# A change to a kernel

A Trainium2 kernel in raw Bass. Each change is traced through the code before it is run; then its result is given, and at the end why.

## The inputs

From the reference program:

~~~python
D_MODEL = 1024
BATCH = 1
SEQ = 512
DEPTH = 1
MEM_LEN = 256
RMS_EPS = 1e-6
RW_HEADS = 8
RW_HEAD_DIM = 64
RW_WIDTH = RW_HEADS * RW_HEAD_DIM
DECAY_LORA = 64
AAA_LORA = 64
LNX_EPS = 64e-5
L2_EPS = 1e-12
SW_HEADS = 8
SW_KV_HEADS = 2
SW_GROUP = SW_HEADS // SW_KV_HEADS
SW_HEAD_DIM = 64
SW_WIDTH = SW_HEADS * SW_HEAD_DIM
SW_KV_WIDTH = SW_KV_HEADS * SW_HEAD_DIM
WINDOW = 128
BLOCK = 128
ROPE_THETA = 10000.0
NEG_INF = -1e30
X_HEADS = 4
X_HEAD_DIM = 128
X_WIDTH = X_HEADS * X_HEAD_DIM
N_BRANCHES = 3
IN_SPLITS = (RW_WIDTH, RW_WIDTH, RW_WIDTH, DECAY_LORA, AAA_LORA, RW_WIDTH,
             SW_WIDTH, SW_KV_WIDTH, SW_KV_WIDTH, SW_WIDTH,
             X_WIDTH, X_WIDTH,
             N_BRANCHES * D_MODEL)
IN_WIDTH = sum(IN_SPLITS)
N_MEM = 256
A_HEADS = 8
HEAD_DIM = 64
A_WIDTH = A_HEADS * HEAD_DIM
IDX_HEADS = 4
IDX_DIM = 64
TOPK_MAX = 256
Q_BLOCK = 128
B_GROUPS = 8
B_WIDTH = D_MODEL - A_WIDTH
CONV_B_WIDTH = 31
MIX_WIDTH = A_WIDTH + B_WIDTH
D_FF = 2816
def setup_inputs(seed=0):
    out = dict(first_inputs(seed))
    for name, value in second_inputs(seed + 1).items():
        if name != "x":
            out[name + "_2"] = value
    return out
def setup_inputs(seed=0):
    import zlib
    import numpy as np
    out = dict(_drawn_inputs(seed))
    spreads = {}
    factors = {'mem_norm_g': 8.0,
     'w2': 3.443,
     'a0': 2.819,
     'k_k': 3.345,
     'lnx_g': 2.698,
     'lnx_b': 8.0,
     'q_norm_g': 8.0,
     'k_norm_g': 8.0,
     'sinks': 8.0,
     'xq_norm_g': 8.0,
     'xk_norm_g': 8.0,
     'norm_mix_g_2': 3.431,
     'conv_b_b_2': 3.574,
     'ln_b_g_2': 5.698,
     'ln_b_b_2': 7.142,
     'norm_cross_g_2': 8.0,
     'norm_mem_g_2': 8.0,
     'norm_ffn_g_2': 3.988,
     'ffn_conv_b_2': 6.032,
     'norm_final_g_2': 2.952}
    for name, (base, spread) in spreads.items():
        noise = np.random.default_rng([zlib.crc32(name.encode()), seed]).standard_normal(out[name].shape)
        drawn = base * np.exp(spread * noise) if base else spread * noise
        out[name] = __import__('jax').numpy.asarray(drawn.astype(out[name].dtype))
    for name, factor in factors.items():
        out[name] = (out[name] * factor).astype(out[name].dtype)
    return out
~~~

## The kernel

This version passes the check below. Parts that the changes do not touch are left out, as marked.

~~~python
import math
from contextlib import ExitStack
import numpy as np
import concourse.bass as bass
from concourse import mybir
P = 128
T = 512
NT = T // P
D = 1024
KD = D // P
M = 256
HD = 64
C = 64
# ... lines 14 to 73 left out
    after = np.where(col > row, MASKED, 0.0)
# ... lines 75 to 80 left out
        self.sem, self.n = sem, 0
    def inc(self, ins):
        ins.then_inc(self.sem, 1)
        self.n += 1
def build(nc, xt, memt, mem2t, weights, cols_d, cst_d, wa2_d, pos_d, pos2_d, out_d):
# ... lines 86 to 90 left out
    ADD, SUB, MUL, MAX, MIN = ALU.add, ALU.subtract, ALU.mult, ALU.max, ALU.min
    with ExitStack() as ctx:
        def sb(name, shape, dt=f32):
            return ctx.enter_context(nc.sbuf_tensor(name, shape, dt))
        def signal(name):
            return Signal(ctx.enter_context(nc.semaphore(name)))
# ... lines 97 to 107 left out
        arena = sb("arena", [P, ARENA])
# ... lines 109 to 121 left out
        kk, bb = take(4, T), take(4, T)
# ... lines 123 to 141 left out
        bT, kT, vT = take(T), take(T), take(T)
        aT = take(8, P)
        RB = take(8, P)
        RK = tmp[:, 1:4:2, :]
        AK = take(8, C)
        WU = take(8, P)
        pair_of_chunks = WU.rearrange("p a b -> p (a b)")
        AB, XX = (pair_of_chunks[:, i * 8 * C:(i + 1) * 8 * C].rearrange("p (a b) -> p a b", a=8) for i in range(2))
        XT, YT = take(8, C), take(8, C)
        ML = take(2, 8, C)
# ... lines 152 to 166 left out
        vwi = take(NT, 68)
# ... lines 168 to 199 left out
        def set_sums(name, n):
            if name == "front sets":
                at = (v, r)[n % 2]
            elif name == "gates":
                at = gate_sums
            elif name == "gates a":
                at = (bb, kk)[n % 2]
            else:
                at = wsum8[:, n % 2]
            return [at[:, i, :] for i in range(4)]
        bank = [ctx.enter_context(nc.psum_tensor(f"bank{i}", [P, T], f32)) for i in range(2)]
# ... lines 211 to 213 left out
        bank += [vpair[:, 0, :], vpair[:, 1, :], apair[:, 0, :], apair[:, 1, :], opair[:, 0, :], opair[:, 1, :]]
        def col(name, i=0, n=1, of=cols):
            o, m = COLS[name]
            assert i + n <= m
            return of[:, o + i:o + i + n]
        def con(name, i=0, n=P):
            o, m = CST[name]
            return cst[:, o + i * n:o + (i + 1) * n]
        def tok(t, n=P):
            return slice(t * n, (t + 1) * n)
        panel_in = [signal(f"panel_in{s}") for s in range(RING)]
        x_in = [signal(f"x_in{i}") for i in range(4)]
        cst_in, cols_in, wa2_in, pos_in, pos2_in, mem_in, mem2_in, out_done = (signal(n) for n in (
            "cst_in", "cols_in", "wa2_in", "pos_in", "pos2_in", "mem_in", "mem2_in", "out_done"))
        dense_done = signal("dense_done")
        dense_act, dense_dve = signal("dense_read_by_act"), signal("dense_read_by_dve")
        v_done, v_read = signal("vbank_done"), signal("vbank_read")
        a_done, a_read = signal("abank_done"), signal("abank_read")
        o_done, o_read = signal("obank_done"), signal("obank_read")
        act_chain, dve_chain, pool_chain = signal("act_chain"), signal("dve_chain"), signal("pool_chain")
        halves, trig_ready = signal("halves"), signal("trig_ready")
        square_ready, total_ready = signal("square_ready"), signal("total_ready")
        sq_ready, rinv_ready, norm_applied = signal("sq_ready"), signal("rinv_ready"), signal("norm_applied")
        raw_ready, raw_used = signal("raw_ready"), signal("raw_used")
        lora_ready, decay_ready, exps_ready, head_done, rk_ready = (signal(n) for n in (
            "lora_ready", "decay_ready", "exps_ready", "head_done", "rk_ready"))
        th_ready, silu_done = signal("th_ready"), signal("silu_done")
        rope_done = signal("rope_done")
# ... lines 242 to 248 stand in the diff
        block1_done, glu_ready, glu_used, u_ready = (signal(n) for n in ("block1_done", "glu_ready", "glu_used", "u_ready"))
        rel_ready, rel_used = signal("rel_ready"), signal("rel_used")
        tap_ready, tap_added, squares_ready = signal("tap_ready"), signal("tap_added"), signal("conv_squares_ready")
        conv_ready, mix_ready, conv_th = signal("conv_ready"), signal("mix_ready"), signal("conv_th")
        ffn_g, ffn_c, ffn_th, ffn_prod = (signal(n) for n in ("ffn_g", "ffn_c", "ffn_th", "ffn_prod"))
        x_final, x_scaled, scale_ready, h_final = (signal(n) for n in ("x_final", "x_scaled_by_pool", "scale_ready", "h_final"))
        part_done, wsum_ready, h_t_ready, prod_t_ready = (signal(n) for n in (
            "part_done", "weight_sums_ready", "h_sums_ready", "prod_sums_ready"))
        operand_ready, sum_done, sum_read, qc_ready = (signal(n) for n in (
            "operand_sums_ready", "square_sum_done", "square_sum_read", "qc_ready"))
        down_used, x_added, p1_copied = signal("down_used"), signal("x_added"), signal("p1_copied")
        mem_early_in = signal("mem_early_in")
        gate_summed, gate_th = signal("gate_summed"), signal("gate_th")
        t_ready, c_read, gates_th = signal("h_operand_sums_ready"), signal("set_c_bank_read"), signal("gates_th")
        p1_sbuf = tmp[:, 2, HT:T]
        den_ready = signal("den_ready")
        sin_ready, decay_th, u_zero = (signal(n) for n in ("sin_ready", "decay_th", "u_zero"))
        ones_in = signal("ones_in")
        h_ready, h_used = signal("h_ready"), signal("h_used")
# ... lines 268 to 281 left out
        GATE_SETS = len(GATES)
        GATE_PAIRS = 7 + 2 + 2
# ... lines 284 to 309 left out
        GATED = [("dve", 4), ("dve", 4), ("dve", 4), ("act", 2), ("dve", 4), ("dve", 4)] * GATE_SETS
# ... lines 311 to 339 left out
        CHUNKS = []
        for j in range(4):
            edges = [0, 2, 4, 6, 8, 10, 11] if j % 2 == 0 else [0, 1, 3, 5, 7, 9, 11]
            for a, b in zip(edges, edges[1:]):
                CHUNKS.append((j, a, b, len(source)))
                for tile in (j, j + 4):
                    for k0 in (a, a + HF):
                        source += range(DOWN0 + FF * tile + k0, DOWN0 + FF * tile + k0 + b - a)
        for first in (GLU - 64, OUT2 + 32, OUT2 + 32 + 64):
            at = source.index(first)
# ... lines 350 to 369 left out
        for m, (_, a, b, at) in enumerate(CHUNKS):
            if (at + 4 * (b - a)) % PB == 0:
                last_user[at // PB] = chunk_end(m)
# ... lines 373 to 375 left out
        def fast_banks(name, n):
            g = start[name]
            return [bank[g % 2], bank[(g + 1) % 2], bank[2], bank[3]] if n % 2 == 0 else bank[4:8]
# ... lines 379 to 386 left out
        def plain_banks(name, n):
            if name == "front sets":
                six = [*bank[0:4], *bank[6:8]]
# ... lines 390 to 392 left out
        def fast_banks_of_gates(n):
            g = start["gates a"] + n
            return (bank[g % 2], bank[6], bank[(g + 1) % 2], bank[7]) if n % 2 == 0 else (bank[2], bank[4], bank[3], bank[5])
        def set_banks(n):
            return bank[4:8] if n % 2 == 0 else bank[0:4]
        def halves_of(a):
            return a[:, 0:HT], a[:, HT:T]
        def window_jobs():
            jobs = []
            for b in range(NT):
                k0 = max(b - 1, 0) * P
                nk = (b + 1) * P - k0
                for kv in range(2):
                    for u_ in range(2):
                        rows, pairs = slice(64 * u_, 64 * u_ + 64), slice(2 * kv, 2 * kv + 2)
                        score = [[(memq[rows, 2 * kv + i, tok(b)], skd[rows, kv, k0:k0 + nk])] for i in range(2)]
                        pv = [(lambda o, rows=rows: o[rows, 0:2 * P],
                               [(sv[:, k0 // P + s, kv * HD:kv * HD + HD], lambda pt, s=s: pt[:, 2 * s * P:2 * (s + 1) * P])
                                for s in range(nk // P)])]
                        mask = con("causal", 1) if b == 0 else con("band", 0, 2 * P)
                        head = COLS["sinks"][0] + 4 * kv + u_
                        jobs.append((nk, HD ** -0.5, score, mask, cols[:, head:head + 3:2], pv,
                                     lambda o, rows=rows: o[rows, 0:2 * P].rearrange("p (i t) -> p i t", i=2),
                                     yb[rows, pairs, tok(b)], yb[rows, pairs, tok(b)]))
            return jobs
        def memory_jobs():
            jobs = []
            for hd in range(4):
                for j in range(2):
                    score = [[(xq[:, hd, tok(2 * j + u_)], km[:, hd, :])] for u_ in range(2)]
                    pv = [(lambda o: o[:, 0:2 * P],
                           [(vm[:, s, tok(hd)], lambda pt, s=s: pt[:, 2 * s * P:2 * (s + 1) * P]) for s in range(2)])]
                    dst = yc[:, hd, tok(j, 2 * P)]
                    jobs.append((M, P ** -0.5, score, None, None, pv, lambda o: o[:, 0:2 * P], dst, dst))
            return jobs
        def sparse_jobs():
            jobs = []
            for b in range(NT):
                nk = (b + 1) * P
                mask = con("causal", 1) if b == 0 else sel[:, b - 1, 0:nk]
                n = 2 if b < 2 else 1
                for p0 in range(0, 4, n):
                    for u_ in range(2):
                        rows, pairs = slice(64 * u_, 64 * u_ + 64), slice(p0, p0 + n)
                        score = [[(q2[rows, p0 + i, tok(b)], kd[rows, 0:nk])] for i in range(n)]
                        pv = [(lambda o, rows=rows, n=n: o[rows, 0:n * P],
                               [(vwi[:, s, 0:HD], lambda pt, s=s, n=n: pt[:, n * s * P:n * (s + 1) * P]) for s in range(nk // P)])]
                        jobs.append((nk, HD ** -0.5, score, mask, None, pv,
                                     lambda o, rows=rows, n=n: o[rows, 0:n * P].rearrange("p (i t) -> p i t", i=n),
                                     mix[rows, pairs, tok(b)], None))
            return jobs
        def cross_jobs():
            jobs = []
            for hd in (0, 2, 1, 3):
                for j in range(2):
                    score = [[(qc[:, 2 * hd + c, tok(2 * j + u_)], k2[:, 2 * hd + c, :]) for c in range(2)] for u_ in range(2)]
                    pv = [(lambda o, c=c: o[:, 2 * c * P:2 * (c + 1) * P],
                           [(v2[:, s, tok(2 * hd + c)], lambda pt, s=s: pt[:, 2 * s * P:2 * (s + 1) * P]) for s in range(2)])
                          for c in range(2)]
                    jobs.append((M, (2 * P) ** -0.5, score, None, None, pv,
                                 lambda o: o[:, :].rearrange("p (c t) -> p c t", c=2),
                                 oc[:, 2 * hd:2 * hd + 2, tok(j, 2 * P)], None))
            return jobs
        def paired_with(j, first):
            return j >= first and (j - first) % 2 == 0
        def scored_in(i, n, first):
            return [j for j in (i,) if j < min(n, first)] + [j for j in (i, i + 1) if paired_with(i, first) and j < n]
        def weighed_in(i, n, first):
            return [j for j in (i - 3,) if 0 <= j < first and j < n] + [
                j for j in (i - 4, i - 3) if paired_with(i - 4, first) and j < n]
        def taken_in(i, n, first):
            return [j for j in (i - 4,) if 0 <= j < first and j < n] + [
                j for j in (i - 5, i - 4) if paired_with(i - 5, first) and j < n]
        LAST_HALVES = [(KD - 2, slice(0, HT)), (KD - 1, slice(HT, T)), (KD - 2, slice(HT, T)), (KD - 1, slice(0, HT))]
        SCALED_BY_POOL = (6, 7)
        MEM_ORDER = (4, 5, 6, 7, 0, 1, 2, 3)
        v_of_jobs = []
        P_BEFORE = 8 + 16
        O_BEFORE = P_BEFORE + (2 + 5 + 2) * NT
        KK_AT = 8
        KK_TILES = {9: (0, 1, 2), 10: (3,)}
        TANH_AT = (11, 17, 20, 23)
        KEYS_AT = (13, 18, 21, 24)
        APPLY_AT = (15, 19, 22, 25)
        MIXED = [(lwa, 12)] + [(k[:, i, :], 4 + i) for i in range(4)] + [
            (dst[:, i, :], m + i) for i in range(4) for dst, m in ((r, 0), (v, 8))]
        SPLIT = 18
        POOL_TAPS = TAPS - 1 + SPLIT - 1
        def even_fills(i):
            return 1, 1, 1
        def sparse_fills(i):
# ... lines 484 to 489 stand in the diff
            mm = nc.tensor.matmul
            bufs = {"att": (SP, PT), "sq": kk, "lo": sq}
            def slot(i):
                return bufs["lo"][:, i, :] if i < 4 else bufs["sq"][:, i - 4, :]
            def mean_square(i):
                return bb[:, i, :] if i < 4 else kk[:, 1, :]
            def rinv_square(i):
                return SP[:, i, :] if i < 4 else PT[:, 0, :]
            state = {"block": 0, "group": 0, "v": 0, "a": 0, "o": 0, "sq": 0, "total": 0, "h": 0}
            def weight():
                b = state["block"]
# ... lines 501 to 505 left out
            def dense_bank():
# ... lines 507 to 510 left out
                return bank[g % 2]
# ... lines 512 to 514 left out
            def dense_pairs(srcs, n=T, every=2):
                o = dense_bank()
                for c, src in enumerate(srcs):
                    last = mm(o[:, 0:n], weight(), src, start=c == 0, stop=c == len(srcs) - 1)
# ... lines 519 to 525 left out
            def dense_normed(order=range(KD)):
                o = dense_bank()
                w = [weight() for _ in range(KD)]
                for n, c in enumerate(order):
                    state["h"] += 1
                    pe.wait_ge(h_ready.sem, state["h"])
                    last = mm(o[:, :], w[c], h[:, c, :], start=n == 0, stop=n == KD - 1)
                end_group(last)
            def fast_sets(name, src, first_half, second_half, after_set={}, split=()):
                for n in range(FAST):
# ... lines 536 to 539 left out
                    def product(o, lhs, rhs):
                        for k in range(4):
                            last = mm(o, lhs(k), rhs(k), start=k == 0, stop=k == 3)
                        return last
                    def summed(i):
                        pe.wait_ge(wsum_ready.sem, 4 * s + i + 1)
                        return lambda k: sums[i][:, tok(k)]
# ... lines 547 to 575 left out
            def plain_set(name, n, at={}):
# ... lines 577 to 580 left out
                def product(o, lhs, rhs):
                    for k in range(4):
                        last = mm(o, lhs(k), rhs(k), start=k == 0, stop=k == 3)
                    return last
                def summed(i):
                    pe.wait_ge(wsum_ready.sem, 4 * s + i + 1)
                    return lambda k: sums[i][:, tok(k)]
# ... lines 588 to 717 left out
            def take_bank(kind):
                b0, done, read = rings[kind]
                n = state[kind]
                state[kind] += 1
                if n >= 2:
                    pe.wait_ge(read.sem, n - 1)
                return bank[b0 + n % 2]
            def take_pair(kind):
                _, _, read = rings[kind]
                n = state[kind]
                state[kind] += 2
                if n:
                    pe.wait_ge(read.sem, n)
                return {"v": vpair, "a": apair, "o": opair}[kind]
# ... lines 732 to 748 left out
            def attention(jobs, work=iter(()), fills=even_fills, inject={}, first=99):
# ... lines 750 to 777 left out
                for i in range(n + 3):
# ... lines 779 to 783 left out
                    if 2 <= i <= n + 1:
# ... lines 785 to 794 left out
                        a_done.inc(last)
# ... lines 796 to 802 left out
            def memory_keys(g):
                o = dense_bank()
                for n in range(2):
                    w = [weight() for _ in range(KD)]
                    for i, c in enumerate(MEM_ORDER):
                        if g == 0 and n == 0:
                            next_h()
                        last = mm(o[:, n * M:(n + 1) * M], w[c], memg[:, c, :], start=i == 0, stop=i == KD - 1)
# ... lines 811 to 817 left out
            single("a", con("ones"), mem_squares[:, MEM_ORDER[0], :], M)
# ... lines 819 to 826 left out
            norm_sums(con("ones"), 2, 1, M)
            fill(work)
            norm_sums(con("ones"), 2, 1, M, first=2)
            fill(work, 4 + 7 + 2)
            norm_sums(con("ones"), 2, 1)
            fill(work)
            norm_sums(con("ones"), 2, 1, first=2)
# ... lines 834 to 838 left out
            norm_sums(con("head_ones"), 2, 1)
            finish(work)
            work = dense_tokens_pairs(h, NT)
            fill(work, 2)
            norm_sums(con("head_ones"), 2, 1, first=2)
            fill(work, 4)
            norm_sums(con("head_ones"), 1, 1, first=4)
# ... lines 846 to 849 left out
            def decay_sums(i):
                pe.wait_ge(lora_ready.sem, 1)
                single("a", wa2[0:64, tok(i)], lwa[0:64, :])
                single("a", wa2[64:128, tok(i)], lwa[64:128, :])
            def bonus_sum(i):
                pe.wait_ge(rk_ready.sem, i + 1)
                single("v", con("head_ones"), E[0])
# ... lines 857 to 863 left out
            inject[KK_AT].append(lambda: norm_sums(con("head_ones"), 4, 1))
# ... lines 865 to 870 left out
            n_ml = 0
            pe.wait_ge(head_done.sem, 4)
            heads = [(2 * i + b, i, 64 * b, 4 * b + i) for i in range(4) for b in range(2)]
            for t in range(NT):
                def gram(o, lhs, rhs):
                    last = [None, None]
                    for hd, i, p0, _ in heads:
                        last[hd % 2] = mm(o[:, hd % 2, tok(i)], lhs[p0:p0 + 64, i, tok(t)], rhs[p0:p0 + 64, i, tok(t)],
                                          start=True, stop=True)
                    return last
                def chunk_gram(o, slot_, lhs, rhs):
                    last = [None, None]
                    for hd, i, p0, _ in heads:
                        at = (4 * slot_ + i) * C
                        for c in range(2):
                            cols_ = tok(2 * t + c, C)
                            last[hd % 2] = mm(o[64 * c:64 * c + 64, hd % 2, at:at + C], lhs[p0:p0 + 64, i, cols_],
                                              rhs[p0:p0 + 64, i, cols_], start=True, stop=True)
                    return last
                def crossed_gram(o, lhs, rhs):
                    for hd, i, p0, _ in heads:
                        if hd % 2:
                            for c in range(2):
                                cols_ = tok(2 * t + c, C)
# ... lines 895 to 917 stand in the diff
                        last = nc.tensor.transpose(o[:, tok(i)], src[:, i, tok(t)], con("ident"))
                    a_done.inc(last)
                o = take_pair("v")
                v_done.inc(chunk_gram(o, 0, bb, kk)[0])
                v_done.inc(crossed_gram(o, bb, kk))
                o = take_pair("o")
                for last in gram(o, bb, r):
                    o_done.inc(last)
                if t == 0:
                    pe.wait_ge(o_read.sem, gates_from)
                fill(work, 4)
                o = take_pair("v")
                chunk_gram(o, 0, kk, bb)
                for last in chunk_gram(o, 1, k, kk):
                    v_done.inc(last)
                transposed(kk)
                transposed(v)
# ... lines 935 to 964 stand in the diff
                            v_done.inc(last)
                fill(work, 4)
# ... lines 967 to 973 stand in the diff
                pe.wait_ge(gram_ready.sem, 3 * t + 3)
                o = take_bank("v")
                for hd, i, p0, at in heads:
                    last = mm(o[p0:p0 + 64, tok(i)], WU[:, at, 0:HD], RB[:, at, :], start=True, stop=True)
                v_done.inc(last)
                o = take_bank("v")
                for hd, i, p0, at in heads:
                    ov = o[p0:p0 + 64, tok(i)]
                    mm(ov, WU[:, at, HD:P], RB[:, at, :], start=True, stop=False)
                    last = mm(ov, vT[:, tok(hd, HD)], RK[:, hd % 2, tok(i)], start=False, stop=True)
                v_done.inc(last)
                pe.wait_ge(tm_ready.sem, 4 * (t + 1))
                o = take_pair("o")
                last = [None, None]
                for i in range(4):
                    for c in range(2):
                        cr = slice(64 * c, 64 * c + 64)
                        for hd, _, p0, at in heads[2 * i:2 * i + 2]:
                            last[c] = mm(o[p0:p0 + 64, c, tok(i, HD)], WU[cr, at, 0:HD], bT[cr, tok(hd, HD)], start=True, stop=True)
                for ins in last:
                    o_done.inc(ins)
                o = take_pair("v")
                for i in range(4):
                    for c in range(2):
                        cr = slice(64 * c, 64 * c + 64)
                        for hd, _, p0, at in heads[2 * i:2 * i + 2]:
                            mm(o[p0:p0 + 64, c, tok(i, HD)], bT[cr, tok(hd, HD)], WU[cr, at, HD:P], start=True, stop=False)
                            last[c] = mm(o[p0:p0 + 64, c, tok(i, HD)], kT[cr, tok(hd, HD)], vT[cr, tok(hd, HD)], start=False, stop=True)
                for ins in last:
                    v_done.inc(ins)
                fill(work, 4 if 0 < t < NT - 1 else 8)
                pe.wait_ge(mn_ready.sem, t + 1)
                if t == NT - 1:
                    finish(work)
                    last_fill = plain_sets("gates a", 4)
                    pe.wait_ge(o_read.sem, state["o"])
                for c in range(2):
# ... lines 1011 to 1017 left out
                    o = take_bank("v")
                    for hd in range(8):
                        i, p0 = hd // 2, 64 * (hd % 2)
                        last = mm(o[p0:p0 + 64, i * C:(i + 1) * C], s[p0:p0 + 64, i * HD:(i + 1) * HD],
                                  r[p0:p0 + 64, i, tok(cc, C)], start=True, stop=True)
                    v_done.inc(last)
                    if cc < 7:
                        o = take_bank("v")
                        for hd in range(8):
                            i, p0 = hd // 2, 64 * (hd % 2)
                            last = mm(o[p0:p0 + 64, i * HD:(i + 1) * HD], MT[p0:p0 + 64, c, i * HD:(i + 1) * HD],
                                      s[p0:p0 + 64, i * HD:(i + 1) * HD], start=True, stop=True)
                        v_done.inc(last)
                    if c == 0 and t < NT - 1:
                        fill(work, 4)
            fill(last_fill)
            for i in range(4):
                pe.wait_ge(lnx_ready.sem, 1)
                single("v", con("head_ones"), rwy[:, i, :])
                fill(last_fill)
            fill(last_fill)
            pe.wait_ge(v_read.sem, state["v"])
            fill(last_fill, 2)
            bufs["lo"] = gn_sq
            norm_sums(con("head_ones"), 2, 1)
            fill(last_fill)
            norm_sums(con("head_ones"), 2, 1, first=2)
            bufs["lo"] = sq
            finish(last_fill)
            for j in range(8):
                if j == 0:
                    pe.wait_ge(norm_applied.sem, 2 + 8 + 5 + 4 + 4)
                if j == 2:
                    state["total"] += 1
                    pe.wait_ge(total_ready.sem, state["total"])
                    single("a", con("ones"), mem2_squares[:, 0, :], M)
# ... lines 1054 to 1057 left out
            pe.wait_ge(v_read.sem, state["v"])
            pe.wait_ge(o_read.sem, state["o"])
# ... lines 1060 to 1062 left out
            dense_tokens(h, NT, 68)
            work = stream([hs] * 12)
            pe.wait_ge(dense_dve.sem, reads("dve", start["index"] + 1))
            for i in range(2):
                single("v", con("rot2"), qi[:, i, :])
            fill(work, 2)
            pe.wait_ge(dense_act.sem, reads("act", start["index"] + 2))
            single("v", con("rot2"), kraw)
# ... lines 1071 to 1107 left out
            pe.wait_ge(o_read.sem, state["o"])
            pe.wait_ge(v_read.sem, state["v"])
# ... lines 1110 to 1144 left out
            fast_stage("cross o", oc, lambda: pe.wait_ge(o_read.sem, state["o"] - 2), lambda: pe.wait_ge(o_read.sem, state["o"]))
# ... lines 1146 to 1219 left out
        def _(act):
# ... lines 1221 to 1231 left out
            def do(ins, sig=act_chain):
                sig.inc(ins)
                act.wait_ge(sig.sem, sig.n)
# ... lines 1235 to 1242 left out
            def a_in():
                st["a"] += 1
                act.wait_ge(a_done.sem, st["a"])
# ... lines 1246 to 1297 left out
            def read_through(reading, stage_, pairs):
                while reading["done"] < through(stage_, pairs):
                    if stage_[reading["done"]][0] == "act":
                        reading["todo"].pop(0)()
                    reading["done"] += 1
            def attention(jobs, stage_=(), todo=(), fills=even_fills, before={}, first=99, outputs=False):
# ... lines 1304 to 1306 left out
                reading = {"done": 0, "todo": list(todo)}
                for i in range(n + 3 if outputs else n + 2):
# ... lines 1309 to 1324 left out
                    if i < n:
# ... lines 1326 to 1331 left out
                        if mask is None:
                            act.wait_ge(v_done.sem, v_of[i] + 1)
# ... lines 1334 to 1340 left out
                    if 2 <= i <= n + 1:
# ... lines 1342 to 1344 left out
                        if outputs and i >= 4:
                            act.wait_ge(o_done.sem, o_base + i - 3 + paired_with(i - 4, first))
                        elif st["pt"] > 2:
                            act.wait_ge(o_done.sem, st["pt"] - 2 + (i >= 4 and paired_with(i - 4, first)))
# ... lines 1349 to 1352 left out
                    for j in taken_in(i + 1, n, first) if outputs else ():
                        view, dst = jobs[j][6:8]
                        st["o"] += 1
                        act.wait_ge(o_done.sem, st["o"] + paired_with(j, first))
                        do_at(fn(dst, view(bank[6 + (st["o"] - 1) % 2]), ACT.Copy), o_read, st["o"])
                read_through(reading, stage_, 4 * len(stage_))
            def a_read_inc(n=1):
                act.sem_inc(a_read.sem, n)
                a_read.n += n
            def a_pair():
                st["a"] += 2
                act.wait_ge(a_done.sem, st["a"])
                return apair
# ... lines 1366 to 1390 left out
            def memory_value(n):
                copy_dense(vm[:, :, tok(n)], dense_in()[:, 0:M].rearrange("p (s d) -> p s d", s=2))
# ... lines 1393 to 1426 left out
            copy_dense(sv, dense_in()[:, :].rearrange("p (s d) -> p s d", s=NT))
# ... lines 1428 to 1436 left out
            def decay_tanh(i):
# ... lines 1438 to 1442 left out
                do(fn(E[0], o[:, :], ACT.Tanh, bias=col("w0", i, of=half), scale=0.5), decay_th)
                a_read_inc()
                o = a_in()
                do(fn(E[5], o[:, :], ACT.Tanh, bias=col("a0", i, of=half), scale=0.5), decay_th)
                a_read_inc()
# ... lines 1448 to 1460 left out
                      [lambda n=n: silu_in(ya[:, n]) for n in range(4)], before=before, first=8)
            act.wait_ge(head_done.sem, 4)
            act.wait_ge(silu_done.sem, 12)
            reading = {"done": 0, "todo": [gate] * GATE_SETS}
            act.wait_ge(o_read.sem, 24)
            for t in range(NT):
                read_through(reading, GATED, 2 * GATE_PAIRS * t)
                if t:
                    act.wait_ge(mn_ready.sem, t)
                o = a_in()
                crossed(aT[:, :, 0:HD], o[:, :].rearrange("p (i b d) -> p i b d", i=4, b=2))
# ... lines 1472 to 1484 stand in the diff
                    read_through(reading, GATED, 2 * (GATE_PAIRS * t + 1 + l))
                o = a_pair()
                do(fn(WU.rearrange("p (b i) d -> p b (i d)", b=2), o[:, :, :], ACT.Copy), wu_ready)
                a_read_inc(2)
                read_through(reading, GATED, 2 * (GATE_PAIRS * t + 7))
            read_through(reading, GATED, GATE_PAIRS * GATE_SETS)
            act.wait_ge(lnx_ready.sem, 5)
            bufs["lo"] = gn_sq
            norms([rwy[:, i, :] for i in range(4)], 1, 1.0 / HD, col("eps_lnx"))
            bufs["lo"] = sq
            for n in range(4):
# ... lines 1496 to 1516 left out
            copy_dense(vwi, dense_in()[:, 0:NT * 68].rearrange("p (t d) -> p t d", t=NT))
# ... lines 1518 to 1521 left out
            def glu_value(i):
                do(fn(ga[:, i % 2], dense_in()[:, :], ACT.Copy), glu_ready)
                dense_act_inc()
            def taps(n):
                while n and st["tap"] < TAPS + SPLIT:
# ... lines 1527 to 1531 left out
                    else:
# ... lines 1533 to 1535 left out
                        do(fn(cprod[:, k % 4], u[:, i, w:w + T], ACT.Copy, scale=weight_), tap_ready)
# ... lines 1537 to 1539 left out
            def relus(t):
                nk = (2 + t) * P
                for hd in range(4):
# ... lines 1543 to 1547 left out
                    a_read_inc()
# ... lines 1549 to 1574 left out
            def conv_tanh():
                for i in range(4):
                    act.wait_ge(conv_ready.sem, 3 + 4 + i + 1)
                    do(fn(tmp[:, i], mix[:, 4 + i, :], ACT.Tanh, bias=col("ln_b_b", i, of=half), scale=col("ln_b_g", i, of=half)), conv_th)
            attention(sparse_jobs(), CROSSKV,
                      [lambda n=n: copy_dense(k2[:, n, :], dense_in()[:, 0:M]) for n in range(7)] +
                      [lambda n=n: copy_dense(v2[:, :, tok(n, M)], dense_in()[:, :].rearrange("p (s d) -> p s d", s=2)) for n in range(4)] +
# ... lines 1582 to 1635 left out
        def _(dve):
# ... lines 1637 to 1646 left out
            def do(ins, sig=dve_chain):
                sig.inc(ins)
                dve.wait_ge(sig.sem, sig.n)
            def signal_now(sig):
                dve.sem_inc(sig.sem, 1)
                sig.n += 1
            def tt(out, a, b, op, sig=dve_chain):
                do(V.tensor_tensor(out, a, b, op), sig)
# ... lines 1655 to 1660 left out
            def copy(out, a, sig=dve_chain):
                do(V.tensor_copy(out, a), sig)
            def v_in(later=0):
                st["v"] += 1
                dve.wait_ge(v_done.sem, st["v"] + later)
# ... lines 1666 to 1671 left out
            def read_through(reading, stage_, pairs):
                while reading["done"] < through(stage_, pairs):
                    f = reading["todo"].pop(0)
                    if f is not None:
                        f()
                    reading["done"] += 1
# ... lines 1678 to 1768 left out
            def attention(jobs, stage_=(), todo=(), fills=even_fills, after={}, first=99, outputs=True, later={}):
                n = len(jobs)
                reading = {"done": 0, "todo": list(todo)}
# ... lines 1772 to 1794 left out
                for i in range(n + 4):
# ... lines 1796 to 1816 left out
                    for j in taken_in(i, n, first):
# ... lines 1818 to 1823 left out
                        dve.wait_ge(o_done.sem, st["o"] + paired_with(j, first))
# ... lines 1825 to 1951 left out
            def decay_sums(i):
# ... lines 1953 to 1956 left out
                do(V.tensor_tensor_scan(E[1], con("restart", 0, T), E[0], 0.0, MUL, ADD))
                sums = E[1].rearrange("p (c t) -> p c t", t=C)
                tt(gexp[:, i, 0:7], sums[:, 0:7, C - 1], sums[:, 0:7, C // 2 - 1], SUB)
                tt(gexp[:, i, 0:7], gexp[:, i, 0:7], sums[:, 1:8, C // 2 - 1], ADD)
                tt(E[2].rearrange("p (c t) -> p c t", t=C), sums, sums[:, :, C // 2 - 1:C // 2].broadcast_to([P, T // C, C]), SUB)
                tt(E[3], E[2], E[0], SUB, decay_ready)
            def decay_keys(i):
# ... lines 1964 to 1969 left out
                tt(bb[:, i, :], kk[:, i, :], E[5], MUL)
            def decay_apply(i):
# ... lines 1972 to 1974 left out
                tt(bb[:, i, :], bb[:, i, :], E[4], MUL)
# ... lines 1976 to 1978 left out
                tt(bonus[:, i, :], o[:, :], v[:, i, :], MUL, v_read)
                signal_now(head_done)
# ... lines 1981 to 1996 left out
            def first_quarter():
                a, b = halves_of(dense_in())
                copy(c21, a)
# ... lines 2000 to 2009 left out
            def last_quarter():
                a, _ = halves_of(dense_in())
                tt(c12, c12, a, ADD, dense_dve)
                signal_now(gate_summed)
# ... lines 2014 to 2021 left out
                stt(tmp[:, 2] if n % 2 else partial[j], gate_out[:, i, :], 1.0, o[:, :], ADD, MUL, dense_dve)
                if n % 2:
                    tt(partial[j], partial[j], tmp[:, 2], ADD)
            reading = {"done": 0, "todo": [f for n in range(GATE_SETS) for f in (
                first_quarter, second_quarter, third_quarter, last_quarter,
                lambda n=n: gated(n, 0), lambda n=n: gated(n, 1))]}
            def v_pair():
                st["v"] += 2
                dve.wait_ge(v_done.sem, st["v"])
                return vpair
            def o_pair():
                st["o"] += 2
                dve.wait_ge(o_done.sem, st["o"])
                return opair
            def o_single():
                st["o"] += 1
                dve.wait_ge(o_done.sem, st["o"])
                return bank[6 + (st["o"] - 1) % 2]
            def each_head(name, n, i=0):
                return con(name, i, n).unsqueeze(1).broadcast_to([P, 8, n])
            def by_bank(a):
                return a.rearrange("p (b i) t -> p b i t", b=2)
            def mask_by_bank(name, i=0):
                return con(name, i, C).unsqueeze(1).unsqueeze(1).broadcast_to([P, 2, 4, C])
            def chunk_product(o, slot_):
                return o[:, :, 4 * slot_ * C:4 * (slot_ + 1) * C].rearrange("p b (i t) -> p b i t", i=4)
            masked = tmp[:, 0].rearrange("p (j t) -> p j t", j=8)
            for t in range(NT):
                read_through(reading, GATED, 2 * GATE_PAIRS * t)
                o = v_pair()
                if t:
                    dve.wait_ge(ml_ready.sem, 5 * t)
                tt(by_bank(AB), chunk_product(o, 0), mask_by_bank("strictC"), MUL, gram_ready)
                for b, part in enumerate((o[:, 0, 0:4 * C], o[:, 1, 4 * C:8 * C])):
                    tt(masked[:, 4 * b:4 * b + 4], part.rearrange("p (i t) -> p i t", i=4),
                       con("levelT", 0, C).unsqueeze(1).broadcast_to([P, 4, C]), MUL, v_read)
                if t:
                    dve.wait_ge(wu_ready.sem, t)
                tt(XT, masked, each_head("ident64", C), ADD, xt_ready)
                if t == 0:
                    dve.wait_ge(silu_done.sem, 12)
                    fast_weights("gates", 0, (0, 1))
                o = v_pair()
                tt(by_bank(masked), chunk_product(o, 0), mask_by_bank("level0"), MUL)
                tt(XX, masked, each_head("ident64", C), ADD, xx_ready)
                tt(by_bank(AK), chunk_product(o, 1), mask_by_bank("strictC"), MUL, gram_ready)
                signal_now(v_read)
                signal_now(v_read)
                o = o_pair()
                tt(RB, o.rearrange("p b (i t) -> p (b i) t", i=4), each_head("inclT", P), MUL, o_read)
                signal_now(o_read)
                if t == 0:
# ... lines 2074 to 2087 stand in the diff
                        tt(RK.rearrange("p b (i t) -> p b i t", i=4), o.rearrange("p b (i t) -> p b i t", i=4),
# ... lines 2089 to 2095 stand in the diff
                tt(rs, rs, o.rearrange("p (i t) -> p i t", i=4), ADD, v_read)
                o = v_in()
                copy(rwy[:, :, tok(t)], o.rearrange("p (i t) -> p i t", i=4), v_read)
                o = o_pair()
                tt(MT.rearrange("p c (i d) -> p c i d", i=4), o[:, :, 0:4 * HD].rearrange("p c (i d) -> p c i d", i=4),
                   con("ident64", 0, HD).unsqueeze(1).unsqueeze(1).broadcast_to([P, 2, 4, HD]), ADD, o_read)
                signal_now(o_read)
                o = v_pair()
                copy(NN, o[:, :, 0:4 * HD], v_read)
                signal_now(v_read)
                signal_now(mn_ready)
                read_through(reading, GATED, 2 * GATE_PAIRS * t + (20 if t == NT - 1 else 18))
                for c in range(2):
                    cc = 2 * t + c
                    src = NN[:, c]
                    if cc:
                        o = v_in()
                        ys = rwy[:, :, tok(cc, C)]
                        tt(ys, ys, o[:, 0:4 * C].rearrange("p (i t) -> p i t", i=4), ADD, v_read)
                        if cc < 7:
                            o = v_in()
                            tt(tmp[:, 2, 0:4 * HD], o[:, 0:4 * HD], NN[:, c], ADD, v_read)
                            src = tmp[:, 2, 0:4 * HD]
                    if cc < 7:
                        tt(St[:, (cc + 1) % 2].rearrange("p (i d) -> p i d", i=4), src.rearrange("p (i d) -> p i d", i=4),
                           gexp[:, :, cc:cc + 1].broadcast_to([P, 4, HD]), MUL, state_ready)
            read_through(reading, GATED, GATE_PAIRS * GATE_SETS)
            signal_now(lnx_ready)
            fast_weights("gates a", 0)
            for i in range(4):
                o = v_in()
                stt(rwy[:, i, :], o[:, :], -1.0 / HD, rwy[:, i, :], MUL, ADD, v_read)
                signal_now(lnx_ready)
# ... lines 2129 to 2142 left out
            for i in range(KD):
                add_square(i, of=mem2_squares)
            plain_take("gates a", 3, gates_a[:, 6:8, :])
            def fast_operand(src, k, n=1):
                def part(k_, late):
                    return src[:, k_:k_ + n, late * HT:late * HT + HT]
                ks = slice(k % 4, k % 4 + n)
# ... lines 2150 to 2158 left out
            def fast_take(name, n):
# ... lines 2160 to 2165 left out
                copy(p1_sbuf, a[:, 0:HT])
# ... lines 2167 to 2170 left out
                tt(uu, u2.unsqueeze(1).broadcast_to([P, 2, HT]), both(c), ADD)
# ... lines 2172 to 2342 left out
            def chunk_sums(m):
                j, k0, k1, at = CHUNKS[m]
# ... lines 2345 to 2451 left out
        def _(pool):
            G = nc.gpsimd
            def do(ins, sig=pool_chain):
                sig.inc(ins)
                pool.wait_ge(sig.sem, sig.n)
# ... lines 2457 to 2465 left out
            for t in range(NT):
                pool.wait_ge(gram_ready.sem, 3 * t + 1)
                for l in range(1, 6):
                    n += 1
                    if n > 2:
                        pool.wait_ge(y_ready.sem, n - 2)
# ... lines 2472 to 2598 left out
~~~

## The check

Each version is built for the chip and then run in the instruction-level simulator with its race detector on. The run must end, and the outputs must be finite and agree with the reference within bounds. A version can fail by a data race, a semaphore race, a deadlock, NaN or inf, wrong values, a read of memory that it has not written, or a refusal by the build. The simulator fills memory that was never written with NaN and refuses most reads of bytes that still belong to an earlier tile.

## Change 1, to the kernel above

~~~diff
--- before.py
+++ after.py
@@ -242,7 +242,8 @@
         bias_ready, exp_done, p_ready, pt_ready = (signal(n) for n in ("bias_ready", "exp_done", "p_ready", "pt_ready"))
         tm_ready, gram_ready, ml_ready, ml_free, wu_ready, state_ready, y_ready = (signal(n) for n in (
             "tm_ready", "gram_ready", "ml_ready", "ml_free", "wu_ready", "state_ready", "y_ready"))
-        xx_ready, xt_ready = signal("xx_ready"), signal("xt_ready")
+        xx_ready, xt_ready = signal("first_xx_ready"), signal("xt_ready")
+        xx_next = signal("xx_of_next_level_ready")
         mn_ready, av_ready = signal("mn_ready"), signal("av_ready")
         lnx_ready = signal("lnx_ready")
         merged_ready = signal("merged_ready")
@@ -484,6 +485,13 @@
             return (1, 1, 1) if i % 2 == 0 else (1, 0, 1)
         def issued(fills, i):
             return sum(sum(fills(k)) for k in range(i + 1))
+        SIDE = {"b": lambda b, i: b, "i": lambda b, i: i % 2, "s": lambda b, i: b ^ (i % 2)}
+        CROSSED = ("b", "i", "b", "i", "s", "b")
+        TURNED = ("s", "s", "s", "b", "i")
+        def place(kind, b, i):
+            return {"b": 4 * b + i, "i": 4 * (i % 2) + 2 * (i // 2) + b, "s": 4 * (b ^ (i % 2)) + i}[kind]
+        def head_at(kind, at):
+            return [(b, i) for b in range(2) for i in range(4) if place(kind, b, i) == at][0]
         block = ctx.enter_context(nc.Block())
         @block.tensor
         def _(pe):
@@ -895,23 +903,18 @@
                                 last = mm(o[64 - 64 * c:128 - 64 * c, 1, (4 + i) * C:(5 + i) * C], lhs[p0:p0 + 64, i, cols_],
                                           rhs[p0:p0 + 64, i, cols_], start=True, stop=True)
                     return last
-                def quad_products(o, lhs, rhs, crossed_in, crossed_out, n=C):
+                def quad_products(o, banks, lhs, rhs, rows_in, rows_out, n=C):
                     last = [None, None]
-                    for i in range(4):
+                    for q in range(4):
                         for c in range(2):
-                            for b in range(2):
-                                k0, m0 = 64 * (c ^ b if crossed_in else c), 64 * (c ^ b if crossed_out else c)
-                                last[b] = mm(o[m0:m0 + 64, b, i * n:(i + 1) * n], lhs[k0:k0 + 64, 4 * b + i, :],
-                                             rhs(b, i)[k0:k0 + 64, :], start=True, stop=True)
+                            for side in range(2):
+                                b, i = head_at(banks, 4 * side + q)
+                                k0, m0 = (64 * (c ^ (SIDE[rows](b, i) if rows else 0)) for rows in (rows_in, rows_out))
+                                last[side] = mm(o[m0:m0 + 64, side, q * n:(q + 1) * n], lhs(b, i)[k0:k0 + 64, :],
+                                                rhs(b, i)[k0:k0 + 64, :], start=True, stop=True)
                     return last
-                def chunk_products(o, lhs, rhs):
-                    for j in range(8):
-                        for c in range(2):
-                            rows = slice(64 * c, 64 * c + 64)
-                            last = mm(o[rows, tok(j, C)], lhs[rows, j, :], rhs[rows, j, :], start=True, stop=True)
-                    return last
-                def of(buf):
-                    return lambda b, i: buf[:, 4 * b + i, :]
+                def of(buf, kind="b"):
+                    return lambda b, i: buf[:, place(kind, b, i), :]
                 def transposed(src):
                     o = take_bank("a")
                     for i in range(4):
@@ -935,30 +938,36 @@
                 fill(work, 4)
                 for l in range(1, 6):
                     n_ml += 1
+                    rows, next_rows, turned = CROSSED[l - 1], CROSSED[l], TURNED[l - 1]
+                    xx_kind, xt_kind = (CROSSED[l - 2], TURNED[l - 2]) if l > 1 else ("b", "b")
                     pe.wait_ge(ml_ready.sem, n_ml)
-                    pe.wait_ge(xx_ready.sem, n_ml)
-                    o = take_pair("a")
-                    for last in quad_products(o, ML[:, n_ml % 2], of(XX), False, True):
-                        a_done.inc(last)
+                    if l == 1:
+                        pe.wait_ge(xx_ready.sem, t + 1)
+                    else:
+                        pe.wait_ge(xx_next.sem, 4 * t + l - 1)
+                    o = take_pair("v")
+                    for last in quad_products(o, rows, of(ML[:, n_ml % 2]), of(XX, xx_kind), None, rows):
+                        v_done.inc(last)
                     fill(work, 2 if l < 5 else 4)
                     if l == 1:
                         pe.wait_ge(gram_ready.sem, 3 * t + 2)
                         pe.wait_ge(tm_ready.sem, 4 * t + 2)
                         o = take_pair("a")
-                        for last in quad_products(o, AK, lambda b, i: vT[:, tok(2 * i + b, HD)], False, True):
+                        for last in quad_products(o, "b", of(AK), lambda b, i: vT[:, tok(2 * i + b, HD)], None, "b"):
                             a_done.inc(last)
                     pe.wait_ge(y_ready.sem, n_ml)
                     pe.wait_ge(xt_ready.sem, n_ml + t)
                     if l < 5:
-                        o = take_pair("v")
-                        for last in quad_products(o, XT, of(YT), True, False):
-                            v_done.inc(last)
-                    o = take_bank("o")
-                    o_done.inc(chunk_products(o, YT, XT))
-                    if l in (2, 3):
-                        transposed(bb if l == 2 else k)
+                        o = take_pair("a")
+                        for last in quad_products(o, rows, of(XT, xt_kind), of(YT, rows), rows, None):
+                            a_done.inc(last)
+                    o = take_pair("o")
+                    for last in quad_products(o, turned, of(YT, rows), of(XT, xt_kind), rows, next_rows):
+                        o_done.inc(last)
                     if l < 5:
                         fill(work, 2)
+                        if l in (2, 3):
+                            transposed(bb if l == 2 else k)
                     else:
                         o = take_pair("v")
                         for last in gram(o, k, r):
@@ -967,7 +976,7 @@
                 pe.wait_ge(xt_ready.sem, n_ml + t + 1)
                 pe.wait_ge(av_ready.sem, t + 1)
                 o = take_pair("a")
-                for last in quad_products(o, XT, of(aT), True, False, P):
+                for last in quad_products(o, "b", of(XT, TURNED[4]), of(aT), "b", None, P):
                     a_done.inc(last)
                 fill(work, 4)
                 pe.wait_ge(wu_ready.sem, t + 1)
@@ -1472,13 +1481,14 @@
                 a_read_inc()
                 token_rows(vT)
                 for l in range(1, 6):
-                    o = a_pair()
-                    do(fn(YT.rearrange("p (b i) t -> p b (i t)", b=2), o[:, :, 0:4 * C], ACT.Copy), y_ready)
-                    a_read_inc(2)
                     if l == 1:
                         o = a_pair()
                         do(fn(aT.rearrange("p (b i) d -> p b i d", b=2)[:, :, :, HD:P],
                               o[:, :, 0:4 * HD].rearrange("p b (i d) -> p b i d", i=4), ACT.Copy), av_ready)
+                        a_read_inc(2)
+                    if l < 5:
+                        o = a_pair()
+                        do(fn(XX.rearrange("p (b i) t -> p b (i t)", b=2), o[:, :, 0:4 * C], ACT.Copy), xx_next)
                         a_read_inc(2)
                     if l in (2, 3):
                         token_rows(bT if l == 2 else kT)
@@ -2074,14 +2084,14 @@
                     fast_weights("gates", 0, (2, 3))
                 read_through(reading, GATED, 2 * (GATE_PAIRS * t + 2))
                 for l in range(1, 6):
-                    if l < 5:
-                        o = v_pair()
-                        xx2 = XX.rearrange("p (b i) t -> p b (i t)", b=2)
-                        tt(xx2, xx2, o[:, :, 0:4 * C], ADD, xx_ready)
-                        signal_now(v_read)
-                        signal_now(v_read)
-                    o = o_single()
-                    tt(XT, XT, o.rearrange("p (j t) -> p j t", j=8), ADD, xt_ready)
+                    o = v_pair()
+                    tt(YT.rearrange("p (b i) t -> p b i t", b=2), chunk_product(o, 0),
+                       con("ident64", 0, C).unsqueeze(1).unsqueeze(1).broadcast_to([P, 2, 4, C]), ADD, y_ready)
+                    signal_now(v_read)
+                    signal_now(v_read)
+                    o = o_pair()
+                    copy(XT.rearrange("p (b i) t -> p b (i t)", b=2), o[:, :, 0:4 * C], xt_ready)
+                    signal_now(o_read)
                     signal_now(o_read)
                     if l == 5:
                         o = v_pair()
@@ -2089,7 +2099,7 @@
                            con("inclT").unsqueeze(1).unsqueeze(1).broadcast_to([P, 2, 4, P]), MUL, gram_ready)
                         signal_now(v_read)
                         signal_now(v_read)
-                    read_through(reading, GATED, 2 * (GATE_PAIRS * t + 2 + l))
+                    read_through(reading, GATED, 2 * (GATE_PAIRS * t + 2 + l) - 1)
                 read_through(reading, GATED, 2 * GATE_PAIRS * t + 17)
                 rs = r[:, :, tok(t)]
                 o = v_in()
~~~

### Trace

**Step 1. The hunks.**
- Signals: `xx_ready` is now named "first_xx_ready"; `xx_next` is new.
- Helpers: `SIDE`, `CROSSED`, `TURNED`, `place` and `head_at`.
- PE products: `quad_products` takes a bank kind and row kinds; `chunk_products` is gone; `of` takes a kind.
- PE levels: product 1 goes to the v pair and product 2 to the a pair. Product 3 takes an o pair instead of one o bank. The transposes follow a fill.
- PE: the final product reads XT in kind `TURNED[4]`.
- ACT: it no longer writes YT; it writes XX for l < 5 and signals `xx_next`.
- DVE: YT = product 1 + identity (`y_ready`); XT is copied from the o pair (`xt_ready`, two `o_read`); the gate reads stop one unit earlier.

**Step 2. Is the algebra the same?** Before, X gained X·ML·X. Now YT holds I + ML·X. Product 2 is XTᵀ·YT = X + X·ML·X, and product 3 is YTᵀ·XT, which is its transpose. Replacing the adds by copies is therefore right. The identity is added on crossed rows, and `each_head("ident64", C)` already serves both 64-row halves of the crossed XT. The values agree.

**Step 3. Do slots and rows agree?** `place` is one-to-one for each kind: "i" gives 4(i%2)+2(i//2)+b and "s" gives 4(b^(i%2))+i.
- l=1: rows b, next i, turned s. XX and XT start as kind b, and XT's rows are crossed by b. YT is kind b. XX leaves as b, and XT as s with rows crossed by i.
- l=2: rows i; `xx_kind` = b and `xt_kind` = s, which match.
- l=4: rows i, next s, turned b.
- l=5: `xx_kind` = i, `xt_kind` = b, rows s, next b, turned i.
- Final: `of(XT, TURNED[4])` is kind i, rows crossed by b, against aT in kind b crossed by b.

Every contraction reads both operands at the same k0. All eight slots and both row halves are written before the 4·C columns are read.

**Step 4. Can two row tiles meet in one bank and quadrant?** The Trainium skill's PSUM page says that TensorE writes from different row tiles into one bank and quadrant collide. The guard is that k0 xor m0 stays constant in a bank, so rows_in ^ rows_out must equal the bank kind. Products 1 and 2 use `rows` against None. For product 3, b^i = s at l=1 to 3, i^s = b at l=4, and s^b = i at l=5, exactly `TURNED`. No quadrant receives two row tiles.

**Step 5. Semaphore values.** `xt_ready` gets 6 per t, and level l waits for 5t+l+t = 6t+l, the first write plus l-1 copies. `xx_ready` gets 1 per t and is waited at t+1. `xx_next` gets 4 per t; l=2 waits 4t+1 and l=5 waits 4t+4. `y_ready` stays at 5 per t, and the pool's `n - 2` still follows the completion of product 1 through DVE's v wait. Each count has one incrementing engine.

**Step 6. Are overwrites in XX, YT and XT ordered?** ACT overwrites XX after product 2's `a_done`; product 2 waited on `y_ready`, which followed product 1. DVE overwrites YT after the next product 1, which waited on `xx_next`, given after product 2; `o_done` covers product 3. DVE overwrites XT after product 3's `o_done`, while product 2 also read XT. The TensorE page states that MATMULs complete in program order, so product 2 is finished. XX shares bytes with WU; ACT writes WU only after the final a pair, and DVE waits `wu_ready` t before its next XX write.

**Step 7. The rings.** The a order on PE is kk, v, AK pair, XX pair (l=1), XX pair, bb (l=2), XX pair, k (l=3), XX pair (l=4), WU pair. ACT takes them in that order. The l=3 pair starts at an odd count within `t`, but `take_pair` waits for all n reads, and `a_read_inc(2)` frees both banks at once. On v, DVE takes YT five times and then RK, as PE issues them. On o, both sides take pairs, and two reads are signalled for each.

**Step 8. Can the gate fills deadlock?** Two fills make one unit, and groups end at units 4, 8, 12, 14, 18 and 22. DVE's limits at l=1..5 are 5, 7, 9, 11 and 13 units. The group starting after fill 26 of `t` falls in l=5's first fill and needs the group ending at fill 22 read, which l=4 did. The group starting after fill 30 follows `gram(o, k, r)` and needs the group ending at fill 26 read; DVE can take that gram and reach 13. Nothing circles.

**Step 9. Who else counts the o ring?** Printed and untouched: `P_BEFORE = 8 + 16` and `O_BEFORE = P_BEFORE + (2 + 5 + 2) * NT`. P_BEFORE is 24, the 16 window and 8 memory jobs. Per t, the old o ring had gram 2, five single banks and the MT pair 2, so 9, and O_BEFORE = 60. The change makes the levels 5·2, so 14 per t and 24 + 56 = 80. The constant is 20 short and no hunk alters it.

What does a short value do? ACT takes no o bank in this loop, so its later absolute values need such a base. Its attention has `act.wait_ge(o_done.sem, o_base + i - 3 + ...)`, `act.wait_ge(o_done.sem, st["pt"] - 2 + ...)` and `act.wait_ge(o_done.sem, st["o"] + ...)`. The lines that put O_BEFORE into these are left out. If `st["o"]` starts at 60, ACT's first wait of about 61 is met by the 80 increments already made, and ACT reads bank 6 or 7 while PE may still write it. If only the PT wait uses it, that wait becomes void. PT reuse would then rest on the transposes' `a_done` and PE order, which may still suffice. The parity survives, since 20 is even, and lower waits cannot hang.

**Step 10. Operands.** Each new DVE instruction has one PSUM input, with fp32 SBUF for the rest. The shapes [P, 2, 4, C] and [P, 2, 4C] agree. ACT's copy into XX is legal. Nothing reads a name before its writer.

**Step 11. Weighing.** The level rewrite itself closes in algebra, layout, tiles and counts. What stays open is the stale O_BEFORE, 60 against an actual 80, which would leave ACT's `o_done` waits in the later attention 20 too low. The forecast is a data race there, on an o bank or PT. A pass remains possible if the unseen use of O_BEFORE feeds only a wait that other edges cover.

Verdict before the run: it fails with a data race (chance of passing: 36 in 100).

### Result

The version failed with a data race.

~~~text
RaceCondition: Single-core race (core 0)
WRITE(arena) without proper synchronization with prior op READ(arena) which is PE instruction #3219, but this WRITE is only synchronized with PE instructions through #3216.
Prior Instruction I-4126 :  PE Matmult wait:S[obank_read]>=80 out=[dt.float32@opair_set:[[1024, 64], [1, 256]]] in=[dt.float32@arena_set+25480:[[32768, 128], [1, 256]], dt.float32@arena_set+14336:[[32768, 128], [1, 64]]] start_tensor_calc=True stop_tensor_calc=True tile_size=(128, 64) tile_position=(0, 0)  update:S[obank_done]++1
Current Instruction I-7661 : ACT Activation wait:S[obank_done]>=62 out=[dt.float32@arena_set+25480:[[32768, 128], [1, 256]]] in=[dt.float32@apair_set+512:[[1024, 128], [1, 256]], 0, 1, 0] func=ActivationFunctionType.Copy  update:S[pt_ready]++1
~~~

## Trying a fix

Step 9 found this fault. The PE read takes `obank_read` 80, so it is the 82nd `obank_done`; ACT waits for 62 before rewriting arena+25480. The gap is the 20 missing from `O_BEFORE`. The constant must count five level pairs per t; its wait then becomes 82.

~~~diff
--- before.py
+++ after.py
@@ -470,5 +470,5 @@
         v_of_jobs = []
         P_BEFORE = 8 + 16
-        O_BEFORE = P_BEFORE + (2 + 5 + 2) * NT
+        O_BEFORE = P_BEFORE + (2 + 2 * 5 + 2) * NT
         KK_AT = 8
         KK_TILES = {9: (0, 1, 2), 10: (3,)}
~~~

With `O_BEFORE` at 80, every ACT wait built on it rises by 20, and the failing one becomes exactly the 82 that PE's read signals. PE does make 14 increments per t, so the higher waits can be met. The v ring also grew by two per t; an absolute count of it in a left-out line could show next, though `v_of_jobs` is likely filled from PE's own counter. A pass is likely. Chance of passing: 88 in 100.

The patched version passed the check.

The pass confirms that the base was 20 short. The patch cures the fault and gives up none of the change; it was not run on a chip. "so it is the 82nd `obank_done`" is off: offset 0 and a wait of 80 fit the first bank of a pair, likely the 81st, while 82 covers the pair. For the same reason 82 is likely not the count that this read itself signals, as the try says. The try guessed how left-out lines fill `v_of_jobs`. No printed line calls `o_single` now.

## Why change 1 failed

The rule, from the message and the code, is that a rewrite of a buffer must be ordered after its last reader, here by a wait for at least the count that includes that reader's increment. In the original kernel the level loop took five single o banks per `t`, so a base of 60 was the true count and ACT's wait covered that reader. The lines that turn `O_BEFORE` into the `o_base` of ACT's wait are left out.

A chip is exposed too: the Trainium skill's architecture page says engines synchronize only through semaphores, so nothing holds ACT until that matmul has read PT. The damage itself is not run.

The trace in hindsight. The forecast was right, and step 9 decided it with the count of 80 against 60.

Step 9 left two victims open because the uses of `O_BEFORE` are not printed. The result shows the PT wait. The doubt whether PE order and the transposes' `a_done` "may still suffice" is settled: ACT's other edges stopped short of the reader. The early read of bank 6 or 7 is not what this message reports.

Steps 3 to 7 on layout, row tiles, counts and rings are borne out, since the patched version keeps those lines and passes. Step 8 rested partly on left-out fill and gate lines; the pass shows no deadlock there.

To carry over. When a change alters how many banks a loop takes from a counted ring, recompute every hand-written base such as `O_BEFORE` that another engine uses for absolute waits; a base that is too low does not make its waits hang, but it can let a buffer be rewritten or a bank be read too early where no other edge orders the two.
